# A change to a kernel

A Trainium2 kernel in raw Bass. Each change is traced through the code before it is run; then its result is given, and at the end why.

## The inputs

From the reference program:

~~~python
D_MODEL = 1024
BATCH = 1
SEQ = 512
DEPTH = 1
DEC_BATCH = 8
DEC_SEQ = 1
PAST_LEN = 4096
PAGE_SIZE = 128
MIX = D_MODEL
RET_WIDTH = MIX // 2
RET_HEADS = 4
RET_DK = RET_WIDTH // RET_HEADS
RET_DV = RET_WIDTH // RET_HEADS
RET_CHUNK = 128
CONV_WIDTH = MIX - RET_WIDTH
CONV_K = 3
IN_COLS = 4 * RET_WIDTH + 3 * CONV_WIDTH
ROPE_BASE = 10000.0
PEER_HEADS = 8
PEER_NKEYS = 128
PEER_NEXPERTS = PEER_NKEYS * PEER_NKEYS
PEER_DKEY = 256
PEER_HALF = PEER_DKEY // 2
PEER_TOPK = 16
PEER_BLOCK = 128
N_MOD = 6
EPS = 1e-6
kernel_name = "hybrid_retention_shortconv_peer_step"
_drawn_inputs = setup_inputs
def setup_inputs(seed: int = 0) -> dict:
    key = jax.random.key(seed)
    ks = jax.random.split(key, 24)
    f32 = jnp.float32
    nrm = lambda k, shape, s: jax.random.normal(k, shape, f32) * s
    D = D_MODEL
    return {
        "x_prompt": nrm(ks[0], (BATCH, SEQ, D), 1.0),
        "x_sample": nrm(ks[1], (DEC_BATCH, DEC_SEQ, D), 1.0),
        "c_prompt": nrm(ks[2], (BATCH, D), 1.0),
        "c_sample": nrm(ks[3], (DEC_BATCH, D), 1.0),
        "state_ret": nrm(ks[4], (DEPTH, DEC_BATCH, RET_HEADS, RET_DK, RET_DV), 0.5),
        "cache_conv": nrm(ks[5], (DEPTH, DEC_BATCH, CONV_K - 1, CONV_WIDTH), 1.0),
        "w_ada": nrm(ks[6], (DEPTH, D, N_MOD * D), 0.5 * D ** -0.5),
        "b_ada": nrm(ks[7], (DEPTH, N_MOD * D), 0.01),
        "g_pre1": 1.0 + nrm(ks[8], (DEPTH, D), 0.05),
        "g_post1": 1.0 + nrm(ks[9], (DEPTH, D), 0.05),
        "g_pre2": 1.0 + nrm(ks[10], (DEPTH, D), 0.05),
        "g_post2": 1.0 + nrm(ks[11], (DEPTH, D), 0.05),
        "w_in": nrm(ks[12], (DEPTH, D, IN_COLS), D ** -0.5),
        "w_out": nrm(ks[13], (DEPTH, MIX, D), MIX ** -0.5),
        "conv_w": nrm(ks[14], (DEPTH, CONV_K, CONV_WIDTH), CONV_K ** -0.5),
        "conv_b": nrm(ks[15], (DEPTH, CONV_WIDTH), 0.01),
        "w_q": nrm(ks[16], (DEPTH, D, PEER_HEADS * PEER_DKEY), D ** -0.5),
        "sub_keys": nrm(ks[17], (DEPTH, PEER_HEADS, 2, PEER_NKEYS, PEER_HALF), PEER_HALF ** -0.5),
        "u_tab": nrm(ks[18], (DEPTH, PEER_NEXPERTS, D), D ** -0.5),
        "v_tab": nrm(ks[19], (DEPTH, PEER_NEXPERTS, D), PEER_HEADS ** -0.5),
    }
def setup_inputs(seed=0):
    import zlib
    import numpy as np
    out = dict(_drawn_inputs(seed))
    spreads = {}
    factors = {'g_post2': 3.875, 'conv_b': 3.468}
    for name, (base, spread) in spreads.items():
        noise = np.random.default_rng([zlib.crc32(name.encode()), seed]).standard_normal(out[name].shape)
        drawn = base * np.exp(spread * noise) if base else spread * noise
        out[name] = __import__('jax').numpy.asarray(drawn.astype(out[name].dtype))
    for name, factor in factors.items():
        out[name] = (out[name] * factor).astype(out[name].dtype)
    return out
~~~

## The kernel

This version passes the check below. Parts that the changes do not touch are left out, as marked.

~~~python
from contextlib import ExitStack
import numpy as np
import concourse.bass as bass
from concourse import mybir
F32 = mybir.dt.float32
F32R = mybir.dt.float32r
U32 = mybir.dt.uint32
ALU = mybir.AluOpType
ACT = mybir.ActivationFunctionType
AX = mybir.AxisListType
P = 128
D = 1024
KD = D // P
SEQ = 512
NS = 8
T = SEQ + NS
TH = T // 2
RH = 4
CHUNKS = SEQ // P
CK = 3
PAST = 4096
EPS = 1e-6
WC = 256
WB = WC // P
NSLOT = 3
PH = 8
NK = 128
TOPK = 16
HK = PH * TOPK
# ... lines 30 to 40 stand in the diff
ADA_AT = [part * KD // WB for part in (0, 2, 5, 6)]
def weight_loads():
    order = [(ADA, n) for n in range(ADA_AT[1])]
    for group in (0, 1, 2, 3, 5, 6, 4):
        order += [(WIN, group * 2 + n) for n in range(2)]
    order += [(ADA, n) for n in range(ADA_AT[1], ADA_AT[2])]
    order += [(WOUT, n) for n in range(D // WC)]
    order += [(ADA, n) for n in range(ADA_AT[2], ADA_AT[3])]
    order += [(WQ, n) for n in range(2 * PH * P // WC)]
    return order
def build(nc, xT, cT, w_ada, b_ada, gains, w_in, w_out, w_q, keysT, utab, vtab, s0, conv_s, conv_w,
          trig, decay, kdecay, consts, starts,
          yT, ret_p, conv_p, ret_s, conv_so, gates_dram, ahead_dram):
    outer = ExitStack()
    with outer:
        def sb(stack, name, shape, dt=F32, side="left"):
            return stack.enter_context(nc.sbuf_tensor(name, shape, dt, side=side))
        def sem(name):
            return outer.enter_context(nc.semaphore(name))
# ... lines 60 to 66 left out
        rs = sb(outer, "rs", [P, T])
        ones, ident, iota = cst[:, 0, :], cst[:, 1, :], cst[:, 2, :]
        ps = outer.enter_context(nc.psum_tensor("ps", [P, 8, 512], F32))
# ... lines 70 to 73 left out
        def residual(note, await_step, m, slot, x_ok):
            rs_of_samples = rs[:, SEQ:T].unsqueeze(1).to_broadcast([P, KD, NS])
            await_step(note(nc.vector.tensor_tensor(tsm[:], m[:, :, SEQ:T], rs_of_samples, ALU.mult)))
            await_step(note(nc.vector.tensor_tensor(tsm[:], tsm[:], co[:, slot, :, 1:1 + NS], ALU.mult)))
            nc.vector.tensor_tensor(x[:, :, SEQ:T], x[:, :, SEQ:T], tsm[:], ALU.add)
            scaled = []
            for k in range(KD + 1):
# ... lines 81 to 83 left out
                if k:
                    await_step(scaled[k - 1])
                    nc.vector.scalar_tensor_tensor(
                        x[:, k - 1, 0:SEQ], m[:, k - 1, 0:SEQ], co[:, slot, k - 1, 0:1], x[:, k - 1, 0:SEQ],
                        ALU.mult, ALU.add).then_inc(x_ok, 1)
# ... lines 89 to 91 left out
        io = dict(xT=xT, cT=cT, b_ada=b_ada, gains=gains, keysT=keysT, utab=utab, vtab=vtab, s0=s0,
                  conv_s=conv_s, conv_w=conv_w, trig=trig, decay=decay, kdecay=kdecay, consts=consts,
                  starts=starts, yT=yT, ret_p=ret_p, conv_p=conv_p, ret_s=ret_s, conv_so=conv_so,
                  gates=gates_dram, cleared=sem("cleared"))
        on_chip = (x, h, mod, cst, gain, co, tsm, rs, ps)
        mixer_stage(nc, sem, sb, pair, halves, residual, on_chip, hh, hl, qp, io,
                    {ADA: w_ada, WIN: w_in, WOUT: w_out, WQ: w_q})
        io["ahead"] = ahead_dram
        peer_stage(nc, sem, sb, pair, halves, residual, on_chip, hh, hl, qp, io)
def mixer_stage(nc, sem, sb, pair, halves, residual, on_chip, hh, hl, qp, io, w_dram):
    x, h, mod, cst, gain, co, tsm, rs, ps = on_chip
    ones, ident = cst[:, 0, :], cst[:, 1, :]
    stack = ExitStack()
    with stack:
# ... lines 106 to 115 left out
        tg = sb(stack, "tg", [P, 4, T])
# ... lines 117 to 119 left out
        kd = sb(stack, "kd", [P, CHUNKS, P])
        so = sb(stack, "so", [P, RH, P])
        t1, t2 = (pr[:].rearrange("p c t -> p (c t)")[:, n * T:(n + 1) * T] for n in range(2))
        cs = sb(stack, "cs", [P, KD, 1 + NS])
# ... lines 124 to 130 stand in the diff
        w_slot = [sem(f"w_slot{n}") for n in range(NSLOT)]
        in_x, in_c, in_cst, in_trig, in_state, in_misc, in_sel = (
            sem(n) for n in ("in_x", "in_c", "in_cst", "in_trig", "in_state", "in_misc", "in_sel"))
        in_dec = [sem(f"in_dec{hd}") for hd in range(RH)]
        stored = sem("mixer_stored")
# ... lines 136 to 156 left out
        g_ok = sem("g_ok")
# ... lines 158 to 184 left out
        Q0, K0, G0, C0, X0, B0, M0 = (RH * n for n in range(7))
# ... lines 186 to 195 left out
        for n, (kind, at) in enumerate(order):
# ... lines 197 to 212 left out
        with nc.Block() as block:
            @block.sync
            def _(sp):
                sp.dma_start(cs[:], io["cT"]).then_inc(in_c, 16)
                def load(n):
                    kind, at = order[n]
                    if n >= NSLOT:
                        last = n - NSLOT
                        if last in split:
                            sp.wait_ge(wl_ok, split.index(last) + 1)
                        else:
                            sp.wait_ge(mod_mm, [m for m in range(last + 1) if m not in split].index(last) + 1)
                    sp.dma_start(wr[:, n % NSLOT], w_dram[kind][at]).then_inc(w_slot[n % NSLOT], 16)
                load(0)
                sp.dma_start(x[:], io["xT"]).then_inc(in_x, 16)
                sp.dma_start(cst[:], io["consts"]).then_inc(in_cst, 16)
                for n in range(1, NSLOT):
                    load(n)
                for dst, name in ((bad[:], "b_ada"), (gain[:], "gains"), (cw[:], "conv_w"),
                                  (exs[:, :, 0:CK - 1, :], "conv_s"), (kde[:], "kdecay")):
                    sp.dma_start(dst, io[name]).then_inc(in_misc, 16)
                for n in range(NSLOT, len(order)):
                    load(n)
                    c = n - ROWS_1 - 7
# ... lines 237 to 245 stand in the diff
                        for hd in range(2):
                            sp.dma_start(dec[:, hd, :], io["decay"][hd]).then_inc(in_dec[hd], 16)
                        sp.dma_start(state, io["s0"]).then_inc(in_state, 16)
                    if n == ROWS_1 + 14:
                        sp.wait_ge(rot_mul, 2 * RH)
                        sp.dma_start(sel, io["starts"]).then_inc(in_sel, 16)
            @block.tensor
            def _(pe):
                done = [0]
# ... lines 255 to 257 left out
                def weights():
                    n = done[0]
                    done[0] += 1
# ... lines 261 to 277 left out
                def ada_turn():
# ... lines 279 to 283 left out
                    for b in range(WB):
                        at = col + ((n - ADA_AT[part]) * WB + b) * (1 + NS)
# ... lines 286 to 436 left out
            def _(act):
# ... lines 438 to 446 left out
                def high(i):
# ... lines 448 to 451 left out
                    nc.scalar.activation(wh[:, i % 2], wr[:, n % NSLOT], ACT.Copy).then_inc(wh_ok, 1)
                def root(n):
                    act.wait_ge(ms_ok, n)
                    nc.scalar.activation(rs[:], rs[:], ACT.Sqrt).then_inc(rt_ok, 1)
                def high_h(n, shift):
                    base = (n - 1) * (1 + KD)
                    act.wait_ge(hk_ok, base + 1)
                    nc.scalar.activation(hh[:, :, SEQ:T], tsm[:], ACT.Copy).then_inc(hh_ok, 1)
                    for k in range(KD):
                        act.wait_ge(hk_ok, base + k + 2)
# ... lines 462 to 473 left out
                for i in range(OUT_AT):
                    if i + 1 < OUT_AT:
                        high(i + 1)
                    if i == V_AT + 1:
                        act.wait_ge(v_mm, 2)
                        nc.scalar.activation(vt[:], ps[:, 0:CHUNKS, :], ACT.Copy).then_inc(v_ok, 1)
                        nc.scalar.activation(vs[:], ps[:, CHUNKS, :], ACT.Copy).then_inc(v_ok, 1)
# ... lines 481 to 495 left out
                for hd in range(RH):
# ... lines 497 to 506 left out
                    nc.scalar.activation(so[:, hd, :], ps[:, 6, 0:P], ACT.Copy).then_inc(st_ok, 1)
# ... lines 508 to 510 left out
                nc.scalar.activation(qk[:, 1, :, SEQ:T], ps[:, 2, 0:RH * NS].rearrange("p (h b) -> p h b", h=RH),
                                     ACT.Copy).then_inc(o_ok, 1)
                def high_rows(hd):
                    act.wait_ge(ret_ok, hd + 1)
                    nc.scalar.activation(hh[:, hd], mix[:, hd], ACT.Copy).then_inc(hh_ok, 1)
# ... lines 516 to 529 left out
                act.wait_ge(stored, 16 * 4)
# ... lines 531 to 547 left out
                for b in range(2 * PH):
# ... lines 549 to 551 left out
                    nc.scalar.activation(halves(qp[:, b, :]), pair((Q2 + b) % RING), ACT.Copy).then_inc(qp_ok, 1)
                act.wait_ge(qp_ok, 2 * PH)
            @block.gpsimd
            def _(pool):
                nc.gpsimd.memset(ext[:, :, 0:CK - 1], 0.0).then_inc(zero_ok, 1)
                nc.gpsimd.memset(blank[:], 0.0).then_inc(blank_ok, 1)
                for n in range(2 * RH):
                    pool.wait_ge(rot_mul, n + 1)
                    nc.gpsimd.tensor_tensor(qk[:, n // RH, n % RH, :], mix[:, n % 2, :], mix[:, 2 + n % 2, :],
                                            ALU.add).then_inc(rot_ok, 1)
                pool.wait_ge(in_state, 16)
                for hd in range(RH):
                    nc.gpsimd.tensor_scalar(state[:, :, hd, :], state[:, :, hd, :], 1.0 - 2.0 ** (-5 - hd),
                                            None, ALU.mult).then_inc(s0_ok, 1)
                pool.wait_ge(u_ok, RH)
                pool.wait_ge(in_misc, 16 * 5)
                pool.dma_start(io["conv_p"], ext[:, :, SEQ:SEQ + CK - 1]).then_inc(stored, 16)
                pool.dma_start(io["conv_so"], exs[:, :, 1:CK, :]).then_inc(stored, 16)
# ... lines 570 to 572 left out
                for hd in range(2, RH):
                    pool.wait_ge(pr_ok, CHUNKS * (hd - 1))
                    pool.dma_start(dec[:, hd % 2, :], io["decay"][hd]).then_inc(in_dec[hd], 16)
                pool.wait_ge(st_ok, RH)
                pool.dma_start(io["ret_p"], so[:]).then_inc(stored, 16)
                pool.wait_ge(sn_ok, NS)
                pool.dma_start(io["ret_s"], state).then_inc(stored, 16)
                pool.wait_ge(stored, 16 * 4)
            @block.vector
            def _(dve):
                done = [0]
# ... lines 584 to 587 left out
                def await_step(n):
                    dve.wait_ge(steps, n)
                def link(ins):
                    await_step(note(ins))
                def low(i):
                    dve.wait_ge(wh_ok, i + 1)
                    nc.vector.tensor_tensor(wl[:, i % 2], wr[:, split[i] % NSLOT], wh[:, i % 2].bitcast(F32),
                                            ALU.subtract).then_inc(wl_ok, 1)
                def coefficients(slot, part, g):
                    m = mod[:, part * KD:(part + 1) * KD, :]
                    gb = gain[:, g, :].unsqueeze(2).to_broadcast([P, KD, 1 + NS])
                    if part % 3 == 1:
                        link(nc.vector.scalar_tensor_tensor(co[:, slot], m, 1.0, gb, ALU.add, ALU.mult))
                    else:
                        link(nc.vector.tensor_tensor(co[:, slot], m, gb, ALU.mult))
# ... lines 603 to 617 left out
                def modulated(n, slot, shift, first_high):
# ... lines 619 to 621 left out
                    nc.vector.tensor_tensor(tsm[:], tsm[:], mod[:, shift * KD:(shift + 1) * KD, 1:1 + NS],
                                            ALU.add).then_inc(hk_ok, 1)
                    for k in range(KD + 2):
                        if k < KD:
                            nc.vector.scalar_tensor_tensor(h[:, k, 0:SEQ], x[:, k, 0:SEQ], co[:, slot, k, 0:1],
                                                           rs[:, 0:SEQ], ALU.mult, ALU.mult).then_inc(hk_ok, 1)
                        if k == 1:
                            dve.wait_ge(hh_ok, first_high + 1)
                            nc.vector.tensor_tensor(hl[:, :, SEQ:T], tsm[:], hh[:, :, SEQ:T].bitcast(F32),
                                                    ALU.subtract).then_inc(hl_ok, 1)
                        if k >= 2:
                            dve.wait_ge(hh_ok, first_high + k)
                            nc.vector.scalar_tensor_tensor(
                                hl[:, k - 2, 0:SEQ], h[:, k - 2, 0:SEQ], mod[:, shift * KD + k - 2, 0:1],
                                hh[:, k - 2, 0:SEQ].bitcast(F32), ALU.add, ALU.subtract).then_inc(hl_ok, 1)
# ... lines 637 to 644 left out
                for i in range(OUT_AT):
# ... lines 646 to 661 left out
                    if V_AT + 6 <= i < V_AT + 8:
                        dve.wait_ge(zero_ok, 1)
                        for b in range(WB * (i - V_AT - 6), WB * (i - V_AT - 5)):
# ... lines 665 to 671 left out
                            nc.vector.tensor_tensor(exs[:, b, CK - 1, :], xv[:, 1, SEQ - TH:TH],
                                                    c[:, SEQ:T], ALU.mult).then_inc(u_ok, 1)
# ... lines 674 to 686 left out
                    if i >= V_AT + 8:
                        for b in range(WB * (i - V_AT - 8), WB * (i - V_AT - 7)):
                            y = halves(mix[:, RH + b, :])
                            dve.wait_ge(proj_mm, B0 + b + 1)
                            nc.vector.tensor_tensor(y, pair((B0 + b) % RING), y, ALU.mult).then_inc(conv_ok, 1)
                for hd in range(RH):
# ... lines 693 to 695 left out
                    for c in range(CHUNKS):
                        dve.wait_ge(sc_mm, CHUNKS * hd + c + 1)
                        nc.vector.tensor_tensor(pr[:, c, 0:SEQ - c * P], ps[:, c, 0:SEQ - c * P],
                                                dec[:, hd % 2, 0:SEQ - c * P], ALU.mult).then_inc(pr_ok, 1)
# ... lines 700 to 711 left out
                for hd in range(RH):
# ... lines 713 to 724 left out
                    nc.vector.tensor_tensor(mix[:, hd, :], t2, mix[:, hd, :], ALU.mult).then_inc(ret_ok, 1)
# ... lines 726 to 728 left out
                for slot, part in ((1, 2), (2, 4)):
                    coefficients(slot, part, slot)
                for i in range(1, D // WC):
                    low(OUT_AT + i)
                inverse_rms(2)
                residual(note, await_step, scr, 1, x1_ok)
                low(Q_AT)
# ... lines 736 to 738 left out
                for i in range(1, 2 * PH * P // WC):
                    low(Q_AT + i)
                coefficients(3, 5, 3)
def peer_stage(nc, sem, sb, pair, halves, residual, on_chip, hh, hl, qp, io):
    x, h, mod, cst, gain, co, tsm, rs, ps = on_chip
    ones, ident, iota = cst[:, 0, :], cst[:, 1, :], cst[:, 2, :]
    starts, widths = cst[0:TT, 3, 0:TOPK], cst[0:TT, 3, TOPK:TOPK + 8]
# ... lines 746 to 752 stand in the diff
    EVERY = 9
# ... lines 754 to 798 stand in the diff
        ag = sb(stack, "ag", [TT, HK])
        acc = h
        squares = qp[:, 0:KD, :]
        in_keys = sem("in_keys")
        w_in = [sem(f"w_in{n}") for n in range(NW)]
# ... lines 804 to 807 left out
        a_kept = [sem(f"a_kept{n}") for n in range(NA)]
        s_mm = sem("s_mm")
        s_ok = sem("s_ok")
        steps = sem("peer_dve")
        settled = sem("settled")
# ... lines 813 to 819 stand in the diff
        ch_ok = sem("ch_ok")
        cl_ok = sem("cl_ok")
        ag_in = [sem(f"ag_in{n}") for n in range(HK // GCH)]
        vg_in = [sem(f"vg_in{n}") for n in range(NG)]
        fg_ok = sem("fg_ok")
        f_mm = sem("f_mm")
        f_ok = sem("f_ok")
        fsq_ok = sem("fsq_ok")
        ft_mm = sem("ft_mm")
        fss_mm, fms_ok, frt_ok = (sem(n) for n in ("fss_mm", "fms_ok", "frt_ok"))
# ... lines 830 to 836 stand in the diff
                def load(m):
                    if m >= NW:
                        sp.wait_ge(ul_ok, m - NW + 1)
# ... lines 840 to 867 stand in the diff
                sp.wait_ge(y_out, 16 * KD // 2)
            @block.tensor
            def _(pe):
                def scores(i, first, past):
                    tile = slice(i * TT, (i + 1) * TT)
                    for m in range(first, past):
                        if i or m >= 2:
                            pe.wait_ge(s_ok, i * 4 + m - 1)
                        for j in range(4 * m, 4 * m + 4):
# ... lines 877 to 882 stand in the diff
                    pe.wait_ge(ul_ok, m + 1)
                    if m >= 3:
                        pe.wait_ge(a_ok, m - 2)
                    out = pair(1 + m % 3)
                    for k in range(KD):
                        hi, lo = (w[:, m % NH, k * P:(k + 1) * P] for w in (uh, ul))
# ... lines 889 to 891 left out
                                                        start=(k == 0 and q == 0), stop=(k == KD - 1 and q == 2))
                    last.then_inc(w_mm, 1)
                    for i in range(1, TILES):
                        if m == score_block(i):
# ... lines 896 to 901 stand in the diff
                    m = NK + n
                    pe.wait_ge(ul_ok, m + 1)
                    pe.wait_ge(cl_ok, n + 1)
                    for k in range(KD):
                        hi, lo = (w[:, m % NH, k * P:(k + 1) * P] for w in (uh, ul))
                        for q, (w, r) in enumerate(((hi, cl), (hi, ch), (lo, ch))):
                            last = nc.tensor.matmul(ps[:, k, 0:ND], w, r[:, n % NL, :],
                                                    start=(n == 0 and q == 0), stop=(n == NK - 1 and q == 2))
                        if n == NK - 1:
                            last.then_inc(f_mm, 1)
                    if n < NK - 1:
                        last.then_inc(w_mm, 1)
                pe.wait_ge(fg_ok, HK)
# ... lines 915 to 929 left out
            def _(act):
                def high(m):
                    act.wait_ge(w_in[m % NW], 16 * (m // NW + 1))
                    if m >= NH:
                        act.wait_ge(w_mm, m - NH + 1)
                    nc.scalar.activation(uh[:, m % NH], us[:, m % NW], ACT.Copy).then_inc(uh_ok, 1)
                def gelu(m):
                    act.wait_ge(w_mm, m + 1)
                    if m >= NA:
                        act.wait_ge(*stored(m - NA))
                    nc.scalar.activation(halves(a[:, m % NA]), pair(1 + m % 3), ACT.Gelu_apprx_tanh).then_inc(a_ok, 1)
                def scores(i, first, past):
                    if i and first == 0:
                        act.wait_ge(pick_ok, i)
                    for m in range(first, past):
                        act.wait_ge(s_mm, i * 4 + m + 1)
                        nc.scalar.activation(s[:, 4 * m:4 * m + 4, :], ps[0:TT, m % 2, :]
                                             .rearrange("p (j n) -> p j n", n=NK), ACT.Copy).then_inc(s_ok, 1)
# ... lines 948 to 966 stand in the diff
                        if i and m == score_block(i) + 1:
                            scores(i, 2, 4)
                        if m == exp_block(i):
                            exponential(i)
                    if 0 <= m + LEAD - NK + 1 < NK:
                        high_coefficients(m + LEAD - NK + 1)
                act.wait_ge(fg_ok, HK)
                for k in range(KD):
                    act.wait_ge(f_mm, k + 1)
                    nc.scalar.activation(squares[:, k, 0:ND], ps[:, k, 0:ND], ACT.Square).then_inc(fsq_ok, 1)
                for q in range(2):
                    act.wait_ge(ft_mm, q + 1)
                    nc.scalar.activation(squares[:, 4 * q:4 * q + 4, ND:T],
                                         ps[:, q, 0:4 * TT].rearrange("p (k t) -> p k t", k=4), ACT.Square)\
                        .then_inc(fsq_ok, 1)
                act.wait_ge(fms_ok, 1)
                nc.scalar.activation(rs[:], rs[:], ACT.Sqrt).then_inc(frt_ok, 1)
# ... lines 984 to 998 stand in the diff
                pool.wait_ge(pick_ok, TILES)
                for m in range(NK - NA, NK):
                    pool.wait_ge(*stored(m))
# ... lines 1002 to 1008 stand in the diff
                        if r >= NG:
                            pool.wait_ge(fg_ok, r - NG + 1)
                        nc.gpsimd.indirect_dma_start(
                            out=vg[:, r % NG, :], out_offset=None, in_=values,
                            in_offset=bass.IndirectOffsetOnAxis(ap=row[:, r:r + 1], axis=0))\
                            .then_inc(vg_in[r % NG], 16)
            @block.vector
            def _(dve):
                done = [0]
# ... lines 1018 to 1020 left out
                def step(ins):
                    done[0] += 1
                    ins.then_inc(steps, 1)
                    return done[0]
                def await_step(n):
                    dve.wait_ge(steps, n)
                def settle():
                    dve.wait_ge(steps, done[0])
                    dve.sem_inc(settled, 1)
                def low():
                    m = lows[0]
                    lows[0] += 1
# ... lines 1033 to 1038 stand in the diff
                        calls[0] = 0
                        low()
                def choose(i):
                    sets = range(2 * PH)
                    calls[0] = 0
                    for j in sets:
                        if j % 4 == 0:
                            dve.wait_ge(s_ok, i * 4 + (j // 4 + 1))
                            dve.sem_inc(settled, 1)
                        last = nc.vector.max(top[:, j, 0:8], s[:, j, :])
                        if j == 2 * PH - 1:
                            step(last)
                        between()
                    settle()
                    for j in sets:
                        last = nc.vector.match_replace(s2[:, j, :], top[:, j, 0:8], s[:, j, :], LOWEST)
# ... lines 1055 to 1110 left out
                    nc.vector.tensor_tensor(ex[:], best[:], best[:, :, 0:1].to_broadcast([TT, PH, TOPK]),
                                            ALU.subtract).then_inc(best_ok, 1)
# ... lines 1113 to 1123 left out
                    wide = work2[:, :, 0:8]
# ... lines 1125 to 1131 left out
                    await_step(done[0] - 1)
                    step(nc.vector.tensor_reduce(pick[:, 0, :], work, AX.X, ALU.add))
                    await_step(done[0] - 1)
                    step(nc.vector.tensor_tensor(start[:], start[:], over[:], ALU.add))
                    settle()
                    step(nc.vector.tensor_tensor(posf[:], posf[:], start[:], ALU.subtract))
                    settle()
                    step(nc.vector.tensor_tensor(work, posf[:].unsqueeze(2).to_broadcast([TT, HK, TOPK]),
                                                 iota[0:TT, 0:TOPK].unsqueeze(1).to_broadcast([TT, HK, TOPK]),
                                                 ALU.is_equal))
                    dve.wait_ge(ex_ok, i + 1)
                    step(nc.vector.tensor_reduce(den[:], ex[:], AX.X, ALU.add))
                    settle()
                    step(nc.vector.tensor_tensor(by_head(work), by_head(work),
                                                 keys_at[:, 1].unsqueeze(2).to_broadcast(shape), ALU.mult))
                    step(nc.vector.reciprocal(den[:], den[:]))
                    between(8)
                    settle()
                    nc.vector.tensor_tensor(gate[:, i, :].rearrange("p (h k) -> p h k", h=PH), ex[:],
# ... lines 1151 to 1175 stand in the diff
                    if r % GCH == 0:
                        part = slice(r, r + GCH)
                        dve.wait_ge(ag_in[r // GCH], 16 * GCH)
                        step(nc.vector.tensor_tensor(ag[:, part], ag[:, part], gate[:, TILES - 1, part], ALU.mult))
                        await_step(done[0])
                    dve.wait_ge(vg_in[r % NG], 16 * (r // NG + 1))
                    if r:
# ... lines 1183 to 1192 stand in the diff
                    choose(i)
                    while lows[0] < FIRST_LOW + A_TILE * (i + 1):
# ... lines 1195 to 1200 stand in the diff
                    if 0 <= n + 1 < NK:
                        low_coefficients(n + 1)
                    while n >= 0 and sums[0] < summed(n):
                        gathered()
                for k in range(KD):
                    dve.wait_ge(fsq_ok, k + 1)
                    nc.vector.tensor_copy(acc[:, k, 0:ND], ps[:, k, 0:ND]).then_inc(f_ok, 1)
                for q in range(2):
                    dve.wait_ge(fsq_ok, KD + q + 1)
                    nc.vector.tensor_copy(acc[:, 4 * q:4 * q + 4, ND:T],
                                          ps[:, q, 0:4 * TT].rearrange("p (k t) -> p k t", k=4)).then_inc(f_ok, 1)
                dve.wait_ge(fss_mm, 1)
                nc.vector.tensor_scalar(halves(rs[:]), pair(1), 1.0 / D, EPS, ALU.mult, ALU.add).then_inc(fms_ok, 1)
                dve.wait_ge(frt_ok, 1)
                await_step(step(nc.vector.reciprocal(rs[:], rs[:])))
                residual(step, await_step, acc, 3, y_ok)
def kernel(**inputs):
# ... lines 1218 to 1232 left out
        np.stack([a[n][0].reshape(KD, P) for n in ("g_pre1", "g_post1", "g_pre2", "g_post2")]).transpose(2, 0, 1))
# ... lines 1234 to 1245 left out
    where = np.concatenate([np.arange(SEQ), np.full(NS, PAST)]).astype(f32)
# ... lines 1247 to 1256 left out
    width = [TOPK // (r + 1) for r in range(TOPK)]
# ... lines 1258 to 1268 left out
    args["gates_dram"] = nc.dram_tensor("gates_dram", (NGRP, P, NCH, GB, CH), F32, kind="Internal").ap()
# ... lines 1270 to 1278 left out
~~~

## The check

Each version is built for the chip and then run in the instruction-level simulator with its race detector on. The run must end, and the outputs must be finite and agree with the reference within bounds. A version can fail by a data race, a semaphore race, a deadlock, NaN or inf, wrong values, a read of memory that it has not written, or a refusal by the build. The simulator fills memory that was never written with NaN and refuses most reads of bytes that still belong to an earlier tile.

## Change 1, to the kernel above

~~~diff
--- before.py
+++ after.py
@@ -30,11 +30,12 @@
 TT = 104
 TILES = T // TT
 ND = T - TT
-CH = ND
-NCH = 1
-GB = 1
-NGRP = NK
+CH = TT // 4
+NCH = ND // CH
+GB = 4
+NGRP = NK // GB
 AHEAD = NK
+SCATTERED = 2
 CLEARS = 16
 LOWEST = -3.0e38
 ADA, WIN, WOUT, WQ = "ada", "in", "out", "q"
@@ -124,7 +125,7 @@
         rows = sb(stack, "rows", [1 + NS, 2, WC])
         bad = sb(stack, "bad", [P, 6 * KD])
         cw = sb(stack, "cw", [P, RH, CK + 1])
-        blank = sb(stack, "blank", [P, ND])
+        blank = sb(stack, "blank", [P, TT * GB])
         sel = tg[:].rearrange("p a t -> p (a t)")[:, 0:NS * P].rearrange("p (b m) -> p b m", b=NS)
         state = scr.rearrange("p a b -> p (a b)")[:, 0:NS * RH * P]\
             .rearrange("p (b h e) -> p b h e", b=NS, h=RH)
@@ -237,9 +238,11 @@
                     if c == 0:
                         sp.wait_ge(blank_ok, 1)
                     if 0 <= c < CLEARS:
-                        size = NK // CLEARS
-                        sp.dma_start(io["gates"][c * size:(c + 1) * size].rearrange("n p a b t -> p n (a b t)"),
-                                     blank[:].unsqueeze(1).to_broadcast([P, size, ND])).then_inc(io["cleared"], 16)
+                        size = NGRP * SCATTERED // CLEARS
+                        i, g = divmod(c * size, NGRP)
+                        sp.dma_start(io["gates"][g:g + size, :, i * TT // CH:(i + 1) * TT // CH]
+                                     .rearrange("g p c a t -> p g (c a t)"),
+                                     blank[:].unsqueeze(1).to_broadcast([P, size, TT * GB])).then_inc(io["cleared"], 16)
                     if n == ROWS_1 + 2:
                         sp.dma_start(tg[:], io["trig"]).then_inc(in_trig, 16)
                     if n == ROWS_1 + 6:
@@ -746,7 +749,7 @@
     ROW = [TOPK // (r + 1) for r in range(TOPK)]
     AT = [sum(ROW[:r]) for r in range(TOPK)]
     NC = sum(ROW)
-    NW, NH, NA, NV, NL, NG = 3, 3, 3, 4, 3, 4
+    NW, NH, NA, NV, NL, NG, NE = 3, 3, 2, 2, 3, 4, 2
     LEAD = 2
     FIRST_LOW = 3
     A_TILE = 16
@@ -754,45 +757,63 @@
     LAST = 2 * NK
     GCH = 16
     G0 = 8
+    OH = 4
+    SPREAD = TILES - 1 - SCATTERED
+    BATCHES = SPREAD * TT // OH
+    B0 = 67
     def score_block(i):
         return A_TILE * i
     def exp_block(i):
         return A_TILE * i + 13
+    def batches(m):
+        return min(BATCHES, max(0, (m - B0) * 5 // 4))
+    def batches_of(m):
+        return range(batches(m - 1), batches(m))
+    def store_at(c):
+        last = -(-(c + 1) * CH // OH)
+        return next(m for m in range(NK) if batches(m) >= last) + 6
     def summed(n):
         return 0 if n < G0 else min(HK, -(-(n - G0 + 1) * HK // (NK - G0 - 1)))
-    stack = ExitStack()
+    stack, early = ExitStack(), ExitStack()
     with stack:
         us = sb(stack, "us", [P, NW, KD * P])
         uh = sb(stack, "uh", [P, NH, KD * P], F32R)
         ul = sb(stack, "ul", [P, NH, KD * P], F32R)
         a = sb(stack, "a", [P, NA, T])
-        keys = sb(stack, "keys", [P, 2 * PH, NK])
         on_h = h[:].rearrange("p k t -> p (k t)")
         s = on_h[0:TT, 0:2 * PH * NK].rearrange("p (j n) -> p j n", n=NK)
         s2 = on_h[0:TT, 2 * PH * NK:4 * PH * NK].rearrange("p (j n) -> p j n", n=NK)
-        cand = sb(stack, "cand", [TT, PH, NC])
-        cand2 = sb(stack, "cand2", [TT, PH, NC])
-        top = sb(stack, "top", [TT, 2 * PH, TOPK])
-        topi = sb(stack, "topi", [TT, 2 * PH, TOPK], U32)
-        topf = sb(stack, "topf", [TT, 2 * PH, TOPK])
-        diff = sb(stack, "diff", [TT, PH, TOPK])
-        best = sb(stack, "best", [TT, PH, TOPK])
-        pos = sb(stack, "pos", [TT, PH, TOPK], U32)
-        posf = sb(stack, "posf", [TT, HK])
-        start = sb(stack, "start", [TT, HK])
-        over = sb(stack, "over", [TT, HK])
-        ex = sb(stack, "ex", [TT, PH, TOPK])
-        den = sb(stack, "den", [TT, PH])
-        pick = sb(stack, "pick", [TT, 2, HK])
-        flat = sb(stack, "flat", [TT, HK])
-        token = sb(stack, "token", [P, 1])
         gate = sb(stack, "gate", [TT, TILES, HK])
         where = sb(stack, "where", [TT, TILES, HK], U32)
         row = sb(stack, "row", [TT, HK], U32)
+        token = sb(stack, "token", [P, 2])
         on_q = qp[:].rearrange("p j t -> p (j t)")
         vg = on_q[0:TT, 0:NG * D].rearrange("p (n d) -> p n d", n=NG)
-        aa = on_q[:, NG * D:NG * D + NV * ND].rearrange("p (n t) -> p n t", n=NV)
-        gt = on_q[:, NG * D + NV * ND:NG * D + 2 * NV * ND].rearrange("p (n t) -> p n t", n=NV)
+        aa = on_q[:, NG * D:NG * D + NV * GB * ND].rearrange("p (n a t) -> p n a t", n=NV, a=GB)
+        keys = sb(early, "keys", [P, 2 * PH, NK])
+        cand = sb(early, "cand", [TT, PH, NC])
+        cand2 = sb(early, "cand2", [TT, PH, NC])
+        top = sb(early, "top", [TT, 2 * PH, TOPK])
+        topi = sb(early, "topi", [TT, 2 * PH, TOPK], U32)
+        topf = sb(early, "topf", [TT, 2 * PH, TOPK])
+        diff = sb(early, "diff", [TT, PH, TOPK])
+        best = sb(early, "best", [TT, PH, TOPK])
+        pos = sb(early, "pos", [TT, PH, TOPK], U32)
+        posf = sb(early, "posf", [TT, HK])
+        start = sb(early, "start", [TT, HK])
+        over = sb(early, "over", [TT, HK])
+        ex = sb(early, "ex", [TT, PH, TOPK])
+        den = sb(early, "den", [TT, PH])
+        pick = sb(early, "pick", [TT, 2, HK])
+        spread = sb(early, "spread", [TT, SPREAD, 2, HK])
+        flat = over
+        quarter = start[:].bitcast(U32)
+        pt = sb(early, "pt", [P, SPREAD, 3, TT])
+        ga = sb(early, "ga", [P, NE, OH, P])
+        eq = sb(early, "eq", [P, NE, OH, P])
+        stage = sb(early, "stage", [P, 2, NK, CH])
+        early.close()
+        gt = sb(stack, "gt", [P, NV, NCH, GB, CH])
         ch = sb(stack, "ch", [P, NL, ND], F32R)
         cl = sb(stack, "cl", [P, NL, ND], F32R)
         fg = sb(stack, "fg", [TT, D])
@@ -813,7 +834,13 @@
         best_ok = sem("best_ok")
         ex_ok = sem("ex_ok")
         pick_ok = sem("pick_ok")
-        scattered = [sem(f"scattered{i}") for i in range(TILES - 1)]
+        scattered = [sem(f"scattered{i}") for i in range(SCATTERED)]
+        pt_mm = sem("pt_mm")
+        pt_ok = sem("pt_ok")
+        eq_ok = sem("eq_ok")
+        g_mm = sem("gate_mm")
+        g_ok = sem("gate_ok")
+        kept = [sem(f"kept{c}") for c in range(2)]
         aa_in = [sem(f"aa_in{n}") for n in range(NV)]
         g_in = [sem(f"g_in{n}") for n in range(NV)]
         c_ok = sem("c_ok")
@@ -830,7 +857,9 @@
         y_ok = sem("y_ok")
         y_out = sem("y_out")
         def stored(n):
-            return a_kept[n % NA], 16 * (n // NA + 1)
+            return a_kept[n % NA], 32 * (n // NA + 1)
+        products = io["ahead"].rearrange("n p t -> (n p t)")
+        rows_of_a = products.rearrange("(g p t) -> g p t", p=P, t=GB * T)
         with nc.Block() as block:
             @block.sync
             def _(sp):
@@ -840,28 +869,44 @@
                     src = io["utab"][m].rearrange("p k e -> p (k e)") if m < NK else io["vtab"][:, m - NK, :]
                     sp.dma_start(us[:, m % NW], src).then_inc(w_in[m % NW], 16)
                 def keep(m):
+                    to, at = rows_of_a[m // GB], m % GB
                     sp.wait_ge(a_ok, m + 1)
-                    sp.dma_start(io["ahead"][m], a[:, m % NA]).then_inc(a_kept[m % NA], 16)
-                def coefficients(n):
-                    if n == 0:
-                        for i in range(TILES - 1):
+                    for low, high, base in ((0, ND, 0), (ND, T, GB * ND)):
+                        width = high - low
+                        sp.dma_start(to[:, base + at * width:base + (at + 1) * width], a[:, m % NA, low:high])\
+                            .then_inc(a_kept[m % NA], 16)
+                def store(c):
+                    sp.wait_ge(g_ok, -(-(c + 1) * CH // OH))
+                    sp.dma_start(io["gates"][:, :, SCATTERED * TT // CH + c].rearrange("g p a t -> p g (a t)"),
+                                 stage[:, c % 2].rearrange("p (g a) t -> p g (a t)", a=GB)).then_inc(kept[c % 2], 16)
+                def coefficients(q):
+                    if q == 0:
+                        for i in range(SCATTERED):
                             sp.wait_ge(scattered[i], 16 * HK)
-                    if n >= NV:
-                        sp.wait_ge(cl_ok, n - NV + 1)
-                    sp.wait_ge(*stored(n))
-                    sp.dma_start(aa[:, n % NV], io["ahead"][n][:, 0:ND]).then_inc(aa_in[n % NV], 16)
-                    if n >= NV:
-                        sp.wait_ge(c_ok, n - NV + 1)
-                    sp.dma_start(gt[:, n % NV], io["gates"][n].rearrange("p a b t -> p (a b t)"))\
-                        .then_inc(g_in[n % NV], 16)
+                        for c in range(2):
+                            sp.wait_ge(kept[c], 16 * (SPREAD * TT // CH // 2))
+                    if q >= NV:
+                        sp.wait_ge(cl_ok, (q - NV + 1) * GB)
+                    for n in range(GB * q, GB * (q + 1)):
+                        sp.wait_ge(*stored(n))
+                    sp.dma_start(aa[:, q % NV], rows_of_a[q][:, 0:GB * ND].rearrange("p (a t) -> p a t", a=GB))\
+                        .then_inc(aa_in[q % NV], 16)
+                    sp.dma_start(gt[:, q % NV], io["gates"][q]).then_inc(g_in[q % NV], 16)
                 load(0)
                 sp.dma_start(keys[:], io["keysT"]).then_inc(in_keys, 16)
                 for m in range(1, LAST):
                     load(m)
                     if 0 <= m - 6 < NK:
                         keep(m - 6)
-                    if 0 <= m - NK + LEAD < NK:
-                        coefficients(m - NK + LEAD)
+                    for c in range(SPREAD * TT // CH):
+                        if m == store_at(c):
+                            store(c)
+                    n = m - NK + LEAD
+                    if n == 0:
+                        coefficients(0)
+                        coefficients(1)
+                    elif 0 < n < NK - GB and n % GB == 0:
+                        coefficients(n // GB + 1)
                 for k in range(0, KD, 2):
                     sp.wait_ge(y_ok, k + 2)
                     sp.dma_start(io["yT"][:, k:k + 2], x[:, k:k + 2]).then_inc(y_out, 16)
@@ -877,6 +922,24 @@
                             last = nc.tensor.matmul(ps[0:TT, m % 2, (j % 4) * NK:(j % 4 + 1) * NK], qp[:, j, tile],
                                                     keys[:, j, :], start=True, stop=True)
                         last.then_inc(s_mm, 1)
+                def turn():
+                    pe.wait_ge(pick_ok, TILES - 1)
+                    pe.wait_ge(s_ok, 4 * TILES)
+                    for i in range(SPREAD):
+                        for j in range(3):
+                            src = gate[:, SCATTERED + i, :] if j == 2 else spread[:, i, j, :]
+                            last = nc.tensor.transpose(ps[:, i, j * TT:(j + 1) * TT], src, ident[0:TT, 0:TT])
+                        last.then_inc(pt_mm, 1)
+                def matrices(b):
+                    pe.wait_ge(eq_ok, b + 1)
+                    if b >= 2:
+                        pe.wait_ge(g_ok, b - 1)
+                    else:
+                        pe.wait_ge(pt_ok, SPREAD)
+                    for t in range(OH):
+                        last = nc.tensor.matmul(ps[:, b % 2, t * P:(t + 1) * P], ga[:, b % NE, t, :],
+                                                eq[:, b % NE, t, :], start=True, stop=True)
+                    last.then_inc(g_mm, 1)
                 pe.wait_ge(in_keys, 16)
                 scores(0, 0, 4)
                 for m in range(NK):
@@ -896,6 +959,11 @@
                             scores(i, 0, 2)
                         if m == score_block(i) + 1:
                             scores(i, 2, 4)
+                    if m == B0 - 1:
+                        turn()
+                    for b in batches_of(m):
+                        matrices(b)
+                pe.wait_ge(g_ok, BATCHES)
                 pe.wait_ge(s_ok, 4 * TILES)
                 pe.wait_ge(a_ok, NK)
                 for n in range(NK):
@@ -948,19 +1016,39 @@
                 def exponential(i):
                     act.wait_ge(best_ok, i + 1)
                     nc.scalar.activation(ex[:], ex[:], ACT.Exp).then_inc(ex_ok, 1)
+                def copied(b):
+                    act.wait_ge(g_mm, b + 1)
+                    at, gates = b * OH, ps[:, b % 2, :].rearrange("p (t n) -> p t n", t=OH)
+                    while at < (b + 1) * OH:
+                        c = at // CH
+                        upto = min((b + 1) * OH, (c + 1) * CH)
+                        if at == c * CH and c >= 2:
+                            act.wait_ge(kept[c % 2], 16 * (c // 2))
+                        last = nc.scalar.activation(
+                            stage[:, c % 2, :, at - c * CH:upto - c * CH].rearrange("p n t -> p t n"),
+                            gates[:, at - b * OH:upto - b * OH, :], ACT.Copy)
+                        at = upto
+                    last.then_inc(g_ok, 1)
                 def high_coefficients(n):
                     act.wait_ge(c_ok, n + 1)
                     if n >= NL:
                         act.wait_ge(w_mm, NK + n - NL + 1)
-                    nc.scalar.activation(ch[:, n % NL], aa[:, n % NV], ACT.Copy).then_inc(ch_ok, 1)
+                    nc.scalar.activation(ch[:, n % NL], aa[:, n // GB % NV, n % GB], ACT.Copy).then_inc(ch_ok, 1)
                 for m in range(LEAD):
                     high(m)
                 scores(0, 0, 4)
                 for m in range(LAST):
                     if m + LEAD < LAST:
                         high(m + LEAD)
+                    for b in batches_of(m - 1):
+                        copied(b)
                     if m < NK:
                         gelu(m)
+                    if m == B0 - 1:
+                        for i in range(SPREAD):
+                            act.wait_ge(pt_mm, i + 1)
+                            nc.scalar.activation(pt[:, i], ps[:, i, 0:3 * TT].rearrange("p (j t) -> p j t", j=3),
+                                                 ACT.Copy).then_inc(pt_ok, 1)
                     for i in range(TILES):
                         if i and m == score_block(i):
                             scores(i, 0, 2)
@@ -984,15 +1072,16 @@
                 act.wait_ge(frt_ok, 1)
             @block.gpsimd
             def _(pool):
-                gates = io["gates"].rearrange("n p a b t -> (n p a b t)").unsqueeze(1)
-                products = io["ahead"].rearrange("n p t -> (n p t)").unsqueeze(1)
+                gates = io["gates"].rearrange("g p c a t -> (g p c a t)").unsqueeze(1)
+                words = products.unsqueeze(1)
                 values = io["vtab"].rearrange("a b d -> (a b) d")
                 pool.wait_ge(io["cleared"], 16 * CLEARS)
-                for i in range(TILES - 1):
+                for i, hd in [(0, hd) for hd in range(4)] + [(1 - n % 2, n // 2 + 4 * (n % 2)) for n in range(PH)]\
+                        + [(1, hd) for hd in range(4, PH)]:
                     pool.wait_ge(pick_ok, i + 1)
-                    for r in range(HK):
-                        if r and r % TOPK == 0:
-                            pool.wait_ge(scattered[i], 16 * r)
+                    if hd:
+                        pool.wait_ge(scattered[i], 16 * TOPK * hd)
+                    for r in range(hd * TOPK, (hd + 1) * TOPK):
                         nc.gpsimd.indirect_dma_start(
                             out=gates, out_offset=bass.IndirectOffsetOnAxis(ap=where[:, i, r:r + 1], axis=0),
                             in_=gate[:, i, r:r + 1], in_offset=None, compute_op=ALU.add).then_inc(scattered[i], 16)
@@ -1002,7 +1091,7 @@
                 for first in range(0, HK, GCH):
                     for r in range(first, first + GCH):
                         nc.gpsimd.indirect_dma_start(
-                            out=ag[:, r:r + 1], out_offset=None, in_=products,
+                            out=ag[:, r:r + 1], out_offset=None, in_=words,
                             in_offset=bass.IndirectOffsetOnAxis(ap=where[:, TILES - 1, r:r + 1], axis=0))\
                             .then_inc(ag_in[r // GCH], 16)
                     for r in range(first, first + GCH):
@@ -1033,6 +1122,19 @@
                     dve.wait_ge(uh_ok, m + 1)
                     nc.vector.tensor_tensor(ul[:, m % NH], us[:, m % NW], uh[:, m % NH].bitcast(F32), ALU.subtract)\
                         .then_inc(ul_ok, 1)
+                    for b in batches_of(m - 1):
+                        one_hots(b)
+                def one_hots(b):
+                    if b == 0:
+                        dve.wait_ge(pt_ok, SPREAD)
+                    if b >= NE:
+                        dve.wait_ge(g_mm, b - NE + 1)
+                    for t in range(OH):
+                        i, at = divmod(b * OH + t, TT)
+                        key1, key2, value = (pt[:, i, j, at:at + 1] for j in range(3))
+                        nc.vector.tensor_scalar(ga[:, b % NE, t, :], iota, key1, value, ALU.is_equal, ALU.mult)
+                        last = nc.vector.tensor_scalar(eq[:, b % NE, t, :], iota, key2, None, ALU.is_equal)
+                    last.then_inc(eq_ok, 1)
                 def between(n=1):
                     calls[0] += n
                     if calls[0] >= EVERY:
@@ -1151,25 +1253,38 @@
                                             den[:].unsqueeze(2).to_broadcast([TT, PH, TOPK]), ALU.mult)
                     step(nc.vector.tensor_reduce(pick[:, 1, :], work, AX.X, ALU.add))
                     settle()
-                    step(nc.vector.scalar_tensor_tensor(flat[:], pick[:, 1, :], float(NK), pick[:, 0, :],
-                                                        ALU.mult, ALU.add))
+                    if SCATTERED <= i < TILES - 1:
+                        nc.vector.tensor_copy(spread[:, i - SCATTERED], pick[:]).then_inc(pick_ok, 1)
+                        return
+                    step(nc.vector.tensor_scalar(quarter, pick[:, 1, :], 1.0 / GB, 0.625, ALU.mult, ALU.add))
                     if i == TILES - 1:
                         step(nc.vector.scalar_tensor_tensor(row[:], pick[:, 0, :], float(NK), pick[:, 1, :],
                                                             ALU.mult, ALU.add))
                     settle()
-                    step(nc.vector.tensor_scalar(flat[:], flat[:], float(T if i == TILES - 1 else ND), float(i * TT),
-                                                 ALU.mult, ALU.add))
-                    settle()
-                    nc.vector.tensor_scalar(where[:, i, :], flat[:], token[0:TT, 0:1], None, ALU.add)\
-                        .then_inc(pick_ok, 1)
+                    step(nc.vector.scalar_tensor_tensor(flat[:], quarter, float(P), pick[:, 0, :],
+                                                        ALU.mult, ALU.add))
+                    step(nc.vector.scalar_tensor_tensor(pick[:, 1, :], quarter, -float(GB), pick[:, 1, :],
+                                                        ALU.mult, ALU.add))
+                    settle()
+                    wide, tall, base = (T, TT, GB * ND) if i == TILES - 1 else (ND, CH, i * TT * GB)
+                    step(nc.vector.tensor_scalar(flat[:], flat[:], float(GB * wide),
+                                                float(base + GB * tall - P * GB * wide), ALU.mult, ALU.add))
+                    settle()
+                    step(nc.vector.scalar_tensor_tensor(flat[:], pick[:, 1, :], float(tall), flat[:],
+                                                        ALU.mult, ALU.add))
+                    settle()
+                    at = token[0:TT, 0:1] if i == TILES - 1 else token[0:TT, 1:2]
+                    nc.vector.tensor_scalar(where[:, i, :], flat[:], at, None, ALU.add).then_inc(pick_ok, 1)
                 def coefficients(n):
-                    dve.wait_ge(aa_in[n % NV], 16 * (n // NV + 1))
-                    dve.wait_ge(g_in[n % NV], 16 * (n // NV + 1))
-                    nc.vector.tensor_tensor(aa[:, n % NV], aa[:, n % NV], gt[:, n % NV], ALU.mult).then_inc(c_ok, 1)
+                    q, at = divmod(n, GB)
+                    dve.wait_ge(aa_in[q % NV], 16 * (q // NV + 1))
+                    dve.wait_ge(g_in[q % NV], 16 * (q // NV + 1))
+                    c = aa[:, q % NV, at].rearrange("p (c t) -> p c t", t=CH)
+                    nc.vector.tensor_tensor(c, c, gt[:, q % NV, :, at, :], ALU.mult).then_inc(c_ok, 1)
                 def low_coefficients(n):
                     dve.wait_ge(ch_ok, n + 1)
-                    nc.vector.tensor_tensor(cl[:, n % NL], aa[:, n % NV], ch[:, n % NL].bitcast(F32), ALU.subtract)\
-                        .then_inc(cl_ok, 1)
+                    nc.vector.tensor_tensor(cl[:, n % NL], aa[:, n // GB % NV, n % GB], ch[:, n % NL].bitcast(F32),
+                                            ALU.subtract).then_inc(cl_ok, 1)
                 def gathered():
                     r = sums[0]
                     sums[0] += 1
@@ -1183,10 +1298,18 @@
                         dve.wait_ge(fg_ok, r)
                     nc.vector.scalar_tensor_tensor(fg[:], vg[:, r % NG, :], ag[:, r:r + 1], fg[:],
                                                    ALU.mult, ALU.add).then_inc(fg_ok, 1)
-                nc.vector.memset(fg[:], 0.0)
                 step(nc.vector.tensor_tensor(rs[:, 0:P], ident, iota, ALU.mult))
                 await_step(done[0])
-                step(nc.vector.tensor_reduce(token[:], rs[:, 0:P], AX.X, ALU.add))
+                step(nc.vector.tensor_reduce(token[:, 0:1], rs[:, 0:P], AX.X, ALU.add))
+                await_step(done[0])
+                step(nc.vector.tensor_scalar(token[:, 1:2], token[:, 0:1], float(CH), None, ALU.is_ge))
+                for c in range(2, TT // CH):
+                    await_step(done[0])
+                    step(nc.vector.scalar_tensor_tensor(token[:, 1:2], token[:, 0:1], float(c * CH), token[:, 1:2],
+                                                        ALU.is_ge, ALU.add))
+                await_step(done[0])
+                step(nc.vector.scalar_tensor_tensor(token[:, 1:2], token[:, 1:2], float((GB - 1) * CH), token[:, 0:1],
+                                                    ALU.mult, ALU.add))
                 for _ in range(FIRST_LOW):
                     low()
                 for i in range(TILES):
@@ -1195,6 +1318,10 @@
                         low()
                 for m in range(lows[0], LAST):
                     n = m - NK
+                    if n == -LEAD:
+                        dve.wait_ge(kept[0], 16 * (SPREAD * TT // CH // 2))
+                        dve.wait_ge(kept[1], 16 * (SPREAD * TT // CH // 2))
+                        nc.vector.memset(fg[:], 0.0)
                     if 0 <= n + LEAD < NK:
                         coefficients(n + LEAD)
                     low()
~~~

### Trace

1. Hunks in order.
   - Constants: CH=26, NCH=16, GB=4, NGRP=32, SCATTERED=2.
   - `blank` becomes [P,416], and the clears cover tiles 0 and 1 only.
   - NA=2, NV=2, NE=2; adds SPREAD=2, BATCHES=52, B0=67 and the batch schedule.
   - Allocation: a new `early` stack, closed before `gt`, `ch`, `cl`, `fg`, `ag`.
   - Semaphores pt_mm, pt_ok, eq_ok, g_mm, g_ok, kept[2] are added.
   - SP: `keep` splits in two, `store` is new, `coefficients` goes by groups of four.
   - PE: `turn` and `matrices` on banks 0 and 1.
   - ACT: `copied` and the pt copies.
   - Pool: scatter order.
   - DVE: `one_hots`, the index arithmetic, token column 1, a later `fg` memset.

2. Gate addresses. The layout [g,p,c,a,t] gives (128g+p)·1664 + 104c + 26a + t. Code: `quarter` = k/4+0.625, which lies between q+0.625 and q+1.375 and rounds to q+1. Then pick1 − 4(q+1) = r−4, and base + 4·tall − P·4·wide cancels both excesses. Result: (128q+p)·1664 + 416i + 26r + token. Token column 1 is t + 78·(t//26), built from is_ge 26, 52, 78; chunk 3 gives t+234 = 3·104 + (t−78). The largest intermediate, about 8.8M, is below 2^24. The formula needs a rounding cast; truncation would break r=0 and 1. The Trainium skill does not say which the cast does, but the chosen offset is centred for rounding.

3. Tile 4 addresses. `keep` writes [0:416] at at·416 and [416:520] at 1664 + at·104 in a row of 2080. The index uses wide=520, tall=104, base=1664, token column 0. They agree.

4. Clears. size=4; c=0..7 gives i=0, g=0..28; c=8..15 gives i=1. Chunks 0..7 are cleared, and `store(c)` writes chunks 8..15 in full. Every byte that `coefficients` loads has a writer.

5. Matrices. `turn` transposes [104,128] to [128,104], three per bank (312 columns). ga[r,p]=(iota==key1)·value and eq[r,n]=(iota==key2); their product is gates[p,n], matching p=pick0, n=pick1. The two pointer scalars are both fp32. Four single start/stop matmuls share a bank at disjoint columns; the skill page on PSUM says `first_mm` clears bits, not data, so finished columns stay.

6. PSUM banks 0 and 1. Could `turn` overwrite scores? `pe.wait_ge(s_ok, 4 * TILES)` precedes it. matrices(0) and (1) wait pt_ok 2; matrices(b) waits g_ok b−1, which is copied(b−2). The second phase waits `g_ok, BATCHES`. The ga/eq slot is reused after g_mm ≥ b−1.

7. Schedule. batches(68)=1, (71)=5, (109)=52. PE issues batch b at iteration p, DVE makes it in low(p+1), ACT copies it at p+1. low(p+1) needs high(p+1) from ACT iteration p−1, and a batch at most two earlier from PE p−1. ACT's high(p+3) needs w_mm p+1, incremented before matrices at p. No cycle.

8. `stage` and `kept`. store_at: 79, 84, 89, 94, 100, 105, 110, 115. Chunk 2 begins in batch 13, copied at ACT 80, which waits kept[0]≥16 from SP 79; that needs ul_ok 77 and gelu(73). Chunk 6 starts in batch 39 at ACT 100, and the store is at SP 100 after load(100), which needs low(97). Chunk 7: ACT 105, SP 105, low(102). Each closes. Two stores on one kept semaphore never fly together, because store(c) waits on a copy that waited for store(c−2). Totals are 64 each, as waited.

9. NA=2. gelu(m) now waits keep(m−2), at SP m+4, needing low(m+1). choose(i) starts with low(16i+2) done; scores(i,2,4) follow gelu(16i+1), needing low(16i+2): met. exponential(i) follows gelu(16i+13), needing low(16i+14): twelve lows inside choose before the ex_ok wait, against eleven before. Many `between` calls stand in left-out lines, and so are not counted here. Five passes over 16 sets plus five over 8 heads would be about 120 calls, 13 lows at EVERY=9, so no failure is shown.

10. low(69), inside choose(4), waits pt_ok. ACT 66 follows gelu(66), needing low(67): done. `turn` needs pick_ok 4, choose(3) finished. Met.

11. `a_kept`: both halves add 16, waits are multiples of 32 and so full sums; the next keep of a slot follows gelu, which waited for the previous one.

12. Group coefficients. SP m=130 waits cl_ok 4: low_coefficients(3) at DVE m=130 needs load(130), issued just before. high_coefficients(3) at ACT 128 needs w_mm 129, the n=0 matmul. The last is q=31 at m=246. `aa` and `gt` reuse both close through cl_ok, as ch_ok and c_ok precede it.

13. Overlap after `early.close()`, byte offsets: gt 0–13312 (keys to topi), ch to 18304, cl to 23296 (pick, spread, pt), fg to 27392 (pt, ga), ag to 27904 (ga, eq). gt loads at SP 126 after ul_ok≥124, later on DVE than choose(4). The fg memset waits both kept totals, hence g_mm 52. cl follows those waits on DVE, which close pt, and one_hots, which waited pt_ok after PE read spread. ag follows stored(127), later on SP than the kept waits. No open overlap.

14. Space. Early: keys 8192, then 18080 by den, 19104 pick, 21152 spread, 23648 pt, 31840 ga+eq, 58464 with stage. Kept part: 36864+4160+2560+2560+512+32 = 46688. Outer as inferable: x, h, hh, hl 66560, qp 33280, small ones 7392 = 107232. Total 212384 against about 212,800, about 400 spare. The lines declaring several outer buffers are left out, so this is close rather than proven.

15. Scatter order. Each tile's heads run 0..7 with waits of 256·hd; different tiles have different tokens, so interleaving never meets one address. The stores run beside the scatters but in chunks 8..15. The skill's warning on accumulate beside a plain write concerns the same bytes; these differ. A detector that takes an indirect output as the whole tensor could object, which no printed line settles.

16. `quarter` and `flat` reuse start and over after their last reads, with settles between. `where` for tiles 2 and 3 is unwritten, yet Pool uses only 0, 1 and 4. `gate` is written before pick_ok on the in-order DVE.

17. No certain fault was found. The riskiest new access is the reuse of `early` bytes by fg and ag, closed by `dve.wait_ge(kept[0], ...)` with kept[1], and by `stored`. Residual risks are space and the store beside scatters. The forecast is a pass.

Verdict before the run: it passes the check (chance of passing: 71 in 100).

### Result

The version deadlocked.

~~~text
DeadlockException: Deadlock detected!
simulate(): machine quiescent with 8 timeline(s) still parked — deadlock:
  Core 0: ACT waits for SP, SP waits for DVE, DVE waits for ACT.
  Core 0: ACT is stuck at I-16464 (Activation, kernel.py:1008): a_kept1 (Sem174) is 1984 and must be >= 2016. SP I-4858 (DMACopy, kernel.py:876) would add 16, but comes 5 instructions after I-4851, where SP is stuck; 3 more instructions would add to it.
  Core 0: SP is stuck at I-4851 (EventSemaphore, just before kernel.py:892): cl_ok (Sem197) is 2 and must be >= 4. DVE I-20690 (TensorTensor, kernel.py:1286) would add 1, but DVE is stuck at it; 125 more instructions would add to it.
  Core 0: DVE is stuck at I-20690 (TensorTensor, kernel.py:1286): ch_ok (Sem196) is 2 and must be >= 3. ACT I-16466 (Activation, kernel.py:1036) would add 1, but comes 1 instruction after I-16464, where ACT is stuck; 125 more instructions would add to it.
  Core 0: PE is stuck at I-12148 (EventSemaphore, just before kernel.py:976): a_ok (Sem172) is 127 and must be >= 128. ACT I-16464 (Activation, kernel.py:1008) would add 1, but ACT is stuck at it.
  Core 0: PL is stuck at I-18047 (EventSemaphore, just before kernel.py:1093): a_kept0 (Sem173) is 2016 and must be >= 2048. SP I-4863 (DMACopy, kernel.py:876) would add 16, but comes 8 instructions after I-4851, where SP is stuck; 1 more instruction would add to it.
~~~

## Trying a fix

ACT's `gelu(127)` waits `stored(125)`: `a_kept1` 2016, at 1984 until `keep(125)` adds 32. SP issues that keep at m=131, but is stuck at m=130 in `coefficients(2)`, on `cl_ok` 4. The count is 2: DVE's `low_coefficients(2)` waits `ch_ok` 3, and ACT's `high_coefficients(2)` follows `gelu(127)` in iteration 127. PE's `a_ok` 128 and Pool's `a_kept0` 2048 are consequences. Step 12 missed this: the change's `n % GB == 0` put the group wait ahead of a keep that NA=2 now needs. The repair must issue `keep(125)` before that wait. Turning groups one iteration later does so; NA=3 needs 2080 more bytes, against about 400 estimated spare. Groups 0 and 1 have no `cl_ok` wait, so the slip stands only here.

~~~diff
--- before.py
+++ after.py
@@ -906,5 +906,5 @@
                         coefficients(0)
                         coefficients(1)
-                    elif 0 < n < NK - GB and n % GB == 0:
+                    elif 1 < n < NK - GB and n % GB == 1:
                         coefficients(n // GB + 1)
                 for k in range(0, KD, 2):
~~~

At m=131 `keep(125)` precedes `coefficients(2)`, so `gelu(127)` can run and `cl_ok` reach 4 from DVE iteration 130, which needs only load(130). Values n=5 to 121 still give groups 2 to 31, and group 2 is first read at DVE iteration 134. `keep(126)` and `keep(127)` gate no GELU. No space is added. Left are the rounding cast in `quarter`, the tile 4 gathers and final values, none compared with the reference yet; a pass is likelier. Chance of passing: 83 in 100.

The patched version passed the check.

The run confirms that the ring is gone and that the outputs agree within bounds; the patched version was not run on a chip. The patch cures the fault and gives up one SP iteration of lead for groups 2 to 31. The forecast's "needs only load(130)" is false: `cl_ok` 4 also needs `high_coefficients(3)`, hence `gelu(127)` and `keep(125)`. Its "must" is too strict as well: with NA=3, `gelu(127)` would wait for `keep(124)`, which SP issues at m=130 before the group wait; only the estimated space speaks against that. Issuing every `keep` one iteration earlier is another place to mend, untested.

## Why change 1 failed

The deciding rule is that a ring of waits, in which the increment that each awaits stands in its queue behind the next wait, cannot be satisfied; it comes from the code and the message. The Trainium skill's page on debugging hangs lists unsatisfiable waits as a cause, so a chip would hang too (not run). Before the change, SP's wait at m=130 asked one count, which follows `gelu(125)`, and NA=3 let that start after `keep(122)`, already issued.

The trace in hindsight. Step 12 went wrong. For its `cl_ok` 4 it went back to `high_coefficients(3)` "at ACT 128", then checked only `load(130)` and the n=0 matmul. It assumed that ACT could reach iteration 128. It also passed over `pe.wait_ge(a_ok, NK)` in front of that matmul, which itself needs `gelu(127)`.

Step 9 already held the missing number: `gelu(m)` waits for `keep(m-2)`, "at SP m+4". For m=127 that is one iteration after the blocking call. Step 9 treated load waits as the only thing that could delay SP there. Joining the two steps closes the ring from printed lines.

Step 17's forecast of a pass falls with it, and its list of residual risks lacks the ring: the deadlock follows on every schedule. The risks left open in steps 14 and 15, the narrow space and stores beside scatters, are untouched by the repair, and the patched version passed the check with them. The build settles the space; for the stores, the run shows only that the check raised nothing.

To carry over. When a change adds a blocking wait to a queue, raises the count that one asks for, or cuts the slots of a ring, list what that queue still has to issue after the wait, and check whether the awaited increment needs any of it first, directly or through other engines. In a software-pipelined loop, check the phase boundary too.
